# A change to a kernel

A Trainium2 kernel in Tile. Each change is traced through the code before it is run; then its result is given, and at the end why.

## The inputs

From the reference program:

~~~python
D_MODEL = 1024
BATCH = 1
SEQ = 1024
DEPTH = 2
N_A_LAYERS = DEPTH // 2
N_B_LAYERS = DEPTH - N_A_LAYERS
MLA_HEADS = 8
QK_NOPE = 128
QK_ROPE = 64
V_HEAD = 128
Q_LORA = 512
KV_LORA = 256
ROPE_THETA = 10000.0
DIFF_HEADS = 8
DIFF_HEAD = 64
DIFF_V = 2 * DIFF_HEAD
LAMBDA_STD = 0.1
D_FF = ((8 * D_MODEL // 3 + 255) // 256) * 256
EPS = 1e-6
Q_BLOCK = 128
NEG_INF = -1e30
kernel_name = "yoco_mla_diffattn_alibi_swiglu"
_drawn_inputs = setup_inputs
def setup_inputs(seed: int = 0) -> dict:
    key = jax.random.key(seed)
    ks = jax.random.split(key, 32)
    def w(k, shape, fan_in):
        return jax.random.normal(k, shape, jnp.float32) * (fan_in ** -0.5)
    def gain(k, shape):
        return 1.0 + 0.02 * jax.random.normal(k, shape, jnp.float32)
    nA, nB = N_A_LAYERS, N_B_LAYERS
    return {
        "x": jax.random.normal(ks[0], (BATCH, SEQ, D_MODEL), jnp.float32),
        "positions": jnp.broadcast_to(jnp.arange(SEQ, dtype=jnp.int32)[None, :], (BATCH, SEQ)),
        "attn_norm": gain(ks[1], (DEPTH, D_MODEL)),
        "ffn_norm": gain(ks[2], (DEPTH, D_MODEL)),
        "final_norm": gain(ks[3], (D_MODEL,)),
        "mla_w_dq": w(ks[4], (nA, D_MODEL, Q_LORA), D_MODEL),
        "mla_q_norm": gain(ks[5], (nA, Q_LORA)),
        "mla_w_uq": w(ks[6], (nA, Q_LORA, MLA_HEADS * (QK_NOPE + QK_ROPE)), Q_LORA),
        "mla_w_dkv": w(ks[7], (nA, D_MODEL, KV_LORA + QK_ROPE), D_MODEL),
        "mla_kv_norm": gain(ks[8], (nA, KV_LORA)),
        "mla_w_ukv": w(ks[9], (nA, KV_LORA, MLA_HEADS * (QK_NOPE + V_HEAD)), KV_LORA),
        "mla_w_o": w(ks[10], (nA, MLA_HEADS * V_HEAD, D_MODEL), MLA_HEADS * V_HEAD),
        "diff_kv_norm": gain(ks[11], (D_MODEL,)),
        "diff_w_k": w(ks[12], (D_MODEL, DIFF_HEADS * 2 * DIFF_HEAD), D_MODEL),
        "diff_w_v": w(ks[13], (D_MODEL, DIFF_HEADS * DIFF_V), D_MODEL),
        "diff_w_q": w(ks[14], (nB, D_MODEL, DIFF_HEADS * 2 * DIFF_HEAD), D_MODEL),
        "diff_lambda_q1": LAMBDA_STD * jax.random.normal(ks[15], (nB, DIFF_HEAD), jnp.float32),
        "diff_lambda_k1": LAMBDA_STD * jax.random.normal(ks[16], (nB, DIFF_HEAD), jnp.float32),
        "diff_lambda_q2": LAMBDA_STD * jax.random.normal(ks[17], (nB, DIFF_HEAD), jnp.float32),
        "diff_lambda_k2": LAMBDA_STD * jax.random.normal(ks[18], (nB, DIFF_HEAD), jnp.float32),
        "diff_subln": gain(ks[19], (nB, DIFF_V)),
        "diff_w_o": w(ks[20], (nB, DIFF_HEADS * DIFF_V, D_MODEL), DIFF_HEADS * DIFF_V),
        "ffn_w_gate_up": w(ks[21], (DEPTH, D_MODEL, 2 * D_FF), D_MODEL),
        "ffn_w_down": w(ks[22], (DEPTH, D_FF, D_MODEL), D_FF),
    }
def setup_inputs(seed=0):
    import zlib
    import numpy as np
    out = dict(_drawn_inputs(seed))
    spreads = {}
    factors = {'attn_norm': 4.331,
     'final_norm': 8.993,
     'mla_q_norm': 8.0,
     'mla_kv_norm': 8.0,
     'diff_kv_norm': 3.66,
     'diff_lambda_k2': 3.642,
     'diff_subln': 39.089,
     'ffn_norm': 8.0,
     'diff_lambda_q1': 3.07,
     'diff_lambda_k1': 4.261}
    for name, (base, spread) in spreads.items():
        noise = np.random.default_rng([zlib.crc32(name.encode()), seed]).standard_normal(out[name].shape)
        drawn = base * np.exp(spread * noise) if base else spread * noise
        out[name] = __import__('jax').numpy.asarray(drawn.astype(out[name].dtype))
    for name, factor in factors.items():
        out[name] = (out[name] * factor).astype(out[name].dtype)
    return out
~~~

## The kernel

This version passes the check below. Parts that the changes do not touch are left out, as marked.

~~~python
# ... lines 1 to 4 stand in the diff
from concourse import mybir
from concourse.masks import make_identity
from concourse._compat import with_exitstack
F32 = mybir.dt.float32
F32R = mybir.dt.float32r
I32 = mybir.dt.int32
AF = mybir.ActivationFunctionType
ALU = mybir.AluOpType
AX = mybir.AxisListType
PSUM = bass.MemoryType.PSUM
DRAM = bass.MemoryType.DRAM
P = 128
D = 1024
S = 1024
HF = 512
KT = D // P
HEADS = 8
# ... lines 22 to 25 left out
NQ = Q_LORA // P
NC_ = KV_LORA // P
ROPE_THETA = 10000.0
D_FF = 2816
NJ = D_FF // P
# ... lines 31 to 38 left out
def _parts(value, bits, n):
    out = []
    for _ in range(n):
        m, e = np.frexp(value)
        part = float(np.ldexp(np.trunc(np.ldexp(m, bits)), int(e) - bits))
# ... lines 44 to 46 left out
def _two_pi_parts():
# ... lines 48 to 50 left out
    for _ in range(8):
        unit = Fraction(2) ** grid
        part = (rest // unit) * unit
# ... lines 54 to 58 left out
def trunk(ctx: ExitStack, tc: tile.TileContext, A: dict, dbg: dict | None = None):
    nc = tc.nc
    dbg = dbg or {}
    def pool(name, bufs=1, stack=ctx, **kw):
        return stack.enter_context(tc.tile_pool(name=name, bufs=bufs, **kw))
    const = pool("const")
    dram = pool("dram", space=DRAM)
    mm = pool("mm", 3, space=PSUM)
    ident = const.tile([P, P], F32, name="ident")
# ... lines 68 to 73 left out
    def gain(which, k):
        c = GAINS[which] + k
        return gains[:, c : c + 1]
    rt = dict(reuse_waits="tile")
    o_hi = dram.tile([HEADS, P, S], F32R, name="o_hi")
    o_lo = dram.tile([HEADS, P, S], F32R, name="o_lo")
    h_spill = dram.tile([2, KT, P, HF], F32, name="h_spill")
    def bank(name="ps"):
        return mm.tile([P, HF], F32, name=name, tag="mm")
    def f32(ap):
        return ap.bitcast(F32)
    def move(dst, src):
        nc.sync.dma_start(out=f32(dst), in_=f32(src))
    def split(dst_hi, dst_lo, src, scale=1.0, sub=None):
        nc.scalar.activation(dst_hi, src, AF.Copy, scale=scale)
        if isinstance(scale, float) and scale == 1.0:
            (sub or nc.vector).tensor_tensor(dst_lo, src, f32(dst_hi), ALU.subtract)
        else:
            nc.vector.scalar_tensor_tensor(dst_lo, src, scale, f32(dst_hi), ALU.mult, ALU.subtract)
    def mm3(ps, parts):
        n = len(parts)
        for i, (lh, ll, rh, rl) in enumerate(parts):
# ... lines 96 to 99 left out
    def rsqrt(v, w):
        y, z, t = (small.tile([P, w], F32, name=n, tag=f"{n}{w}") for n in ("rsy", "rsz", "rst"))
        nc.vector.tensor_scalar(y.bitcast(I32), v.bitcast(I32), -0.5, 1597463007.0, ALU.mult, ALU.add)
        nc.vector.tensor_tensor(z, y, y, ALU.mult)
        nc.vector.tensor_tensor(z, z, v, ALU.mult)
        nc.vector.tensor_scalar(t, z, 0.375, -1.25, ALU.mult, ALU.add)
        nc.vector.tensor_tensor(t, t, z, ALU.mult)
        nc.vector.scalar_tensor_tensor(y, t, 1.875, y, ALU.add, ALU.mult)
        nc.vector.tensor_tensor(z, y, y, ALU.mult)
        nc.vector.tensor_tensor(z, z, v, ALU.mult)
        nc.vector.tensor_scalar(z, z, -0.5, 1.5, ALU.mult, ALU.add)
        nc.vector.tensor_tensor(y, y, z, ALU.mult)
        return y
    def mm3_steps(ps, parts, every):
        n = len(parts)
        for i, (lh, ll, rh, rl) in enumerate(parts):
            nc.tensor.matmul(ps, lhsT=lh, rhs=rh, start=i == 0, stop=False)
            nc.tensor.matmul(ps, lhsT=lh, rhs=rl, start=False, stop=False)
            nc.tensor.matmul(ps, lhsT=ll, rhs=rh, start=False, stop=i == n - 1)
# ... lines 119 to 154 stand in the diff
    l0 = ExitStack()
    keep = pool("keep", stack=l0)
    cqh = [[keep.tile([P, HF], F32R, name=f"cqh{k}{f}") for f in range(2)] for k in range(NQ)]
    cql = [[keep.tile([P, HF], F32R, name=f"cql{k}{f}") for f in range(2)] for k in range(NQ)]
    ckh = [[keep.tile([P, HF], F32R, name=f"ckh{k}{f}") for f in range(2)] for k in range(NC_)]
    ckl = [[keep.tile([P, HF], F32R, name=f"ckl{k}{f}") for f in range(2)] for k in range(NC_)]
    with tc.using_default_side("right"):
        late = pool("late", stack=l0)
# ... lines 163 to 167 left out
    right = ExitStack()
    with tc.using_default_side("right"):
        tmpa = pool("tmpa", 5, stack=right)
        tabs = pool("tabs", stack=right)
        wa_p = pool("wa", stack=right)
        xs = pool("xs", 8, stack=right)
    mm2 = pool("mm2a", 5, stack=right, space=PSUM)
    def trig_tables():
        w = S // 4
        c4 = tabs.tile([P, S], F32, name="c4")
        s4 = tabs.tile([P, S], F32, name="s4")
# ... lines 179 to 233 left out
    NA = 7
# ... lines 235 to 240 left out
    for k in range(KT):
        xt[k] = load_x(0, k)
        raw = wa_p.tile([P, NA * P], F32, name="war", tag="war", bufs=3)
# ... lines 244 to 253 left out
    for f in range(2):
        tok = slice(f * HF, (f + 1) * HF)
        acc = [mm2.tile([P, HF], F32, name="acc", tag="mm2") for _ in range(5)] + [bank() for _ in range(2)]
        norm = Norm(tmpa, D, adder=nc.gpsimd)
        for k in range(KT):
            if (f, k) == (0, 2):
                c4, s4, cs = trig_tables()
# ... lines 261 to 266 left out
            for n in range(NA):
                cols = slice(n * P, (n + 1) * P)
# ... lines 269 to 274 left out
        for which, dim, lo_n, n_t, dst_h, dst_l in (("q", Q_LORA, 0, NQ, cqh, cql), ("kv", KV_LORA, NQ, NC_, ckh, ckl)):
            norm = Norm(tmpa, dim, fast=f == 1)
# ... lines 277 to 297 left out
    for g in range(2):
        ws = []
        for i in range(2):
            raw = wa_p.tile([P, NQ * P], F32, name="wrr", tag="war", bufs=3)
# ... lines 302 to 310 left out
                ps = mm2.tile([P, HF], F32, name="psr", tag="mm2")
# ... lines 312 to 343 left out
    PAIRW = 2 * P
    wp = pool("w0", 2, stack=l0, **rt)
    qk = pool("qk0", 2, stack=l0, **rt)
    vp = pool("v0", 16, stack=l0, **rt)
    att = pool("att0", 2, stack=l0, **rt)
    scp = pool("sc0", 2, stack=l0, space=PSUM, **rt)
    tpp = pool("tp0", 1, stack=l0, space=PSUM, **rt)
    class Transposed:
        def __init__(self, pool_):
            self.pool, self.hi, self.lo = pool_, {}, {}
        def take(self, p, qt):
            qs = slice((qt % 2) * P, (qt % 2 + 1) * P)
            for g in range(0, qt + 1, 4):
                n = min(4, qt + 1 - g)
                if g not in self.hi:
                    self.hi[g] = self.pool.tile([P, 4, PAIRW], F32R, name="pth", tag="pth", bufs=3)
                    self.lo[g] = self.pool.tile([P, 4, PAIRW], F32R, name="ptl", tag="ptl", bufs=3)
# ... lines 361 to 365 left out
        def values(self, ps, vh, vl, c):
            last = 2 * c + 1
# ... lines 368 to 376 left out
    def weight(src, width, pool_):
        raw = pool_.tile([P, width], F32, name="wraw", tag=f"wraw{width}")
# ... lines 379 to 383 left out
    heads = {}
    def project0(h):
        st = heads.setdefault(h, {})
        def prep():
            st["wq"] = weight(A["wuqn"][h], NQ * P, wp)
            st["wk"] = weight(A["wuk"][h], NC_ * P, wp)
            for nm in ("q", "k"):
                for part in ("h", "l"):
                    st[nm + part] = qk.tile([P, S], F32R, name=nm + part, tag=nm + part)
            st["qr"] = qk.tile([P, S], F32R, name="qr", tag="qr")
            for part in range(4):
                move(st["qr"][part * 32 : (part + 1) * 32], qr_d[part, h])
        def proj(nm, f):
            tok = slice(f * HF, (f + 1) * HF)
            wh, wl = st["w" + nm]
            srch, srcl, n = (cqh, cql, NQ) if nm == "q" else (ckh, ckl, NC_)
            ps = bank("psp")
            yield from mm3_steps(ps, [(wh[:, k * P : (k + 1) * P], wl[:, k * P : (k + 1) * P], srch[k][f], srcl[k][f]) for k in range(n)], 2)
            split(st[nm + "h"][:, tok], st[nm + "l"][:, tok], ps)
# ... lines 403 to 421 left out
        st = heads[h]
        w = (qt + 1) * P
        q = slice(qt * P, (qt + 1) * P)
        ps = scp.tile([P, S], F32, name="sc", tag="sc")
# ... lines 426 to 442 left out
    def out0(h, c, tr):
        st, even = heads[h], heads[h - h % 2]
        ps = bank("pso")[:, :PAIRW]
# ... lines 446 to 450 left out
        cols = slice(c * PAIRW, (c + 1) * PAIRW)
        move(o_hi[h, :, cols], oh)
        move(o_lo[h, :, cols], ol)
    def attention(units, scores, out, project, att_pool, early, ahead, in_flight, score_us, chain_us, free_us, evac_us=1.6):
# ... lines 455 to 479 left out
        def fill():
# ... lines 481 to 487 left out
        scored, outs, trs, done = [], [], {}, set()
# ... lines 489 to 544 left out
        def do_out():
            nonlocal now
            o = outs[0]
            wait = next(o[3], "end")
# ... lines 549 to 553 left out
        with tc.manual_schedule(engines={mybir.EngineType.PE}):
            while True:
                can = [(f(), d) for f, d in ((can_score, do_score), (can_transpose, do_transpose), (can_out, do_out))]
                can = [(t, d) for t, d in can if t is not None]
# ... lines 558 to 560 left out
                elif budget:
                    fill()
                    now += 1.3
                elif can:
                    now = min(t for t, _ in can)
                else:
                    break
    units0 = [(h, qt) for h in range(HEADS) for qt in range(8)]
    attention(units0, scores0, out0, project0, att, 2, 3, 2, lambda qt: 0.27 * (qt + 1),
              lambda qt: 1.6 + 0.45 * (qt + 1), lambda qt: 0.9 + 0.28 * (qt + 1))
    l0.close()
    tail = ExitStack()
    xa = pool("xa", stack=tail, **rt)
# ... lines 574 to 581 stand in the diff
        def __init__(self, where, **names):
            self.where, self.names, self.turn = where, names, {}
        def tile(self, shape, dtype, name, tag, bufs=None):
            places = self.names[tag]
# ... lines 586 to 592 stand in the diff
        hp = pool(f"h{layer}", stack=body, **rt)
        z2 = pool(f"z2{layer}", stack=body, **rt)
        mm2 = pool(f"mmf{layer}", stack=body, space=PSUM, **rt)
        def zpool(place):
            return z1 if int(place[1:]) < 10 else z2
        tags = Tags(zpool, ss=("z10", "z11"), t=("z12", "z13"), r=("z9",), res=("z0", "z1", "z2", "z3"),
                    st=("z4", "z5", "z6", "z7"), s1=("z0", "z1", "z2"))
        def htile(n, f, name="h"):
            return hp.tile([P, HF], F32, name=name, tag=f"h{n}{f}")
        def xtile(i, s):
            where = xa if in_xa(i, s) else xb
# ... lines 604 to 618 stand in the diff
        for f in range(2):
            tok = slice(f * HF, (f + 1) * HF)
            ot = []
            for k in range(KT):
                a, b = xtile(5 * f + k // 4, k % 4)
                move(a, o_h[k, :, tok])
                move(b, o_l[k, :, tok])
                ot.append((a, b))
            norm = Norm(tags, D, fast=f == 1)
            for n in range(KT):
                ws = []
                for i in range(2):
                    r = raw(A[f"wo{layer}"][n, :, i * HF : (i + 1) * HF])
                    w = wtile()
                    split(*w, r)
                    ws.append(w)
                res = tags.tile([P, HF], F32, "res", "res")
                nc.sync.dma_start(out=res, in_=resid[f, n])
                ps = acc_a()
                mm3(ps, [(*(t[:, (k % 4) * P : (k % 4 + 1) * P] for t in ws[k // 4]), *ot[k]) for k in range(KT)])
                t = h[f][n] = htile(n, f)
                nc.vector.tensor_tensor(t, ps, res, ALU.add)
                nc.sync.dma_start(out=h_mid[f, n], in_=t)
                norm.add(t)
            norms.append(norm)
            if f == 0:
                r = norm.finish()
                for k in range(KT):
                    t = h[0][k]
                    nc.vector.scalar_tensor_tensor(t, t, gain(f"ffn{layer}", k), r, ALU.mult, ALU.mult)
# ... lines 649 to 658 stand in the diff
                return self.b[i]
            def sub(self, dst, a, b):
                w = self.np * P
                nc.gpsimd.tensor_tensor(dst[:, :w], a[:, :w], b[:, :w], ALU.subtract)
# ... lines 663 to 673 stand in the diff
                    elif j == 4:
                        src = self.sub(b(1), b(3), b(1))
                    elif j == 6:
# ... lines 677 to 685 stand in the diff
            wh, wl = cols.get(i)
            n = len(xs[i])
            for k, (xh, xl) in enumerate(xs[i]):
                c = slice(k * P, (k + 1) * P)
                nc.tensor.matmul(ps, lhsT=wh[:, c], rhs=xh, start=start and k == 0, stop=False, skip_group_check=not start)
                nc.tensor.matmul(ps, lhsT=wh[:, c], rhs=xl, start=False, stop=False, skip_group_check=not start)
                nc.tensor.matmul(ps, lhsT=wl[:, c], rhs=xh, start=False, stop=k == n - 1, skip_group_check=not start)
        def up(j):
            cols = Columns([A["wgu"][layer, j, :, b] for b in range(4)], 4)
            m = j % 2
            s1 = tags.tile([P, HF], F32, "s1", "s1") if j < 3 else htile(4 + m, 1, "s1")
            a = acc_a()
            product(a, 0, cols, x)
            nc.scalar.activation(s1, a, AF.Copy)
            yield
            b = bank("pb")
            product(b, 1, cols, x)
# ... lines 703 to 706 left out
            s2 = htile(m, 0, "s2")
            nc.scalar.activation(s2, a, AF.Copy)
            yield
            c = acc_c()
            product(c, 3, cols, x)
            s5 = htile(4 + m, 0, "s5")
            nc.scalar.activation(s5, c, AF.Copy)
            yield
            product(a, 4, cols, x, start=False)
            nc.vector.tensor_tensor(s5, s5, a, ALU.add)
            yield
            product(c, 5, cols, x, start=False)
            nc.vector.tensor_tensor(s2, s2, c, ALU.add)
            nc.vector.tensor_tensor(s2, s2, s1, ALU.mult)
            nc.sync.dma_start(out=act_d[j, 0], in_=s2)
            yield
            product(a, 6, cols, x, start=False)
            sg = htile(m, 1, "sg")
            nc.scalar.activation(sg, a, AF.Silu)
# ... lines 726 to 742 stand in the diff
            yield
            b = bank("pb")
            product(b, 1, cols, xs)
            add(h11, b)
            yield
            product(a, 2, cols, xs, start=False)
            add(h12, a)
            yield
            c = acc_c()
            product(c, 3, cols, xs)
            add(h22, c)
            yield
            product(a, 4, cols, xs, start=False)
            add(h22, a)
            yield
            product(c, 5, cols, xs, start=False)
            add(h12, c)
            yield
# ... lines 761 to 782 stand in the diff
            xs[i].append(t)
        r = norms[1].finish()
        ups = [up(j) for j in range(NJ)]
        for j in range(2):
            next(ups[j]), next(ups[j])
        for k in range(4):
            a21, a22 = h[1][k], h[1][k + 4]
            for t, kk in ((a21, k), (a22, k + 4)):
# ... lines 791 to 835 stand in the diff
            nc.sync.dma_start(out=A["dbg"][h], in_=f32(o_hi[h]))
        return
    dist_d = dram.tile([HEADS, P, S], F32, name="dist_d")
    lam = const.tile([P, 1], F32, name="lam")
    subg = const.tile([P, 1], F32, name="subg")
    def positions_and_lambda(z):
# ... lines 842 to 844 left out
        posq = const.tile([P, KT], I32, name="posq")
        nc.sync.dma_start(out=posq, in_=A["posq"])
        qhf, qlf = (const.tile([P, KT], F32, name="q" + part) for part in ("hi", "lo"))
        parts(posq, KT, (qhf, qlf))
        for c in range(2):
            posk = z.tile([P, HF], I32, name="posk", tag="z0")
            nc.sync.dma_start(out=posk, in_=A["positions"][0:1, c * HF : (c + 1) * HF].partition_broadcast(P))
            khf = z.tile([P, HF], F32, name="khi", tag="z1")
            klf = z.tile([P, HF], F32, name="klo", tag="z2")
            parts(posk, HF, (khf, klf))
            for qt in range(4 * c, 8):
# ... lines 856 to 858 left out
                nc.vector.tensor_scalar(dn[:, :w], khf[:, :w], qhf[:, qt : qt + 1], 65536.0, ALU.subtract, ALU.mult)
                nc.vector.tensor_scalar(d2[:, :w], klf[:, :w], qlf[:, qt : qt + 1], None, ALU.subtract)
                nc.vector.tensor_tensor(dn[:, :w], dn[:, :w], d2[:, :w], ALU.add)
                if qt // 4 == c:
                    nc.gpsimd.affine_select(
                        out=dn[:, w - P : w], in_=dn[:, w - P : w], pattern=[[-1, P]], base=0, channel_multiplier=1,
                        compare_op=ALU.is_ge, fill=NEG,
# ... lines 866 to 868 left out
        nc.sync.dma_start(out=lv[:, : 4 * 64], in_=A["lams"].partition_broadcast(P))
        ls, le = (const.tile([P, 2], F32, name=n) for n in ("ls", "le"))
        for i in range(2):
            pr = lv[:, 256 + 64 * i : 320 + 64 * i]
            nc.vector.tensor_tensor(pr, lv[:, 128 * i : 128 * i + 64], lv[:, 128 * i + 64 : 128 * i + 128], ALU.mult)
            nc.vector.tensor_reduce(ls[:, i : i + 1], pr, AX.X, ALU.add)
        nc.scalar.activation(le, ls, AF.Exp)
# ... lines 876 to 906 stand in the diff
        c = GAINS[which] + k0
        m = n // 2
        out = []
        for i in range(2):
            raw = z1.tile([P, HF], F32, name="wr", tag=f"z{i}")
            nc.sync.dma_start(out=raw, in_=src[:, i * HF : (i + 1) * HF])
            wh = z1.tile([P, HF], F32R, name="wh", tag=f"z{2 + 2 * t + i}")
            wl = z1.tile([P, HF], F32R, name="wl", tag=f"z{6 + 2 * t + i}")
            r3 = raw.rearrange("p (k c) -> p k c", k=m)
            g = gains[:, c + i * m : c + (i + 1) * m].unsqueeze(2).to_broadcast([P, m, width])
            nc.gpsimd.tensor_tensor(r3, r3, g, ALU.mult)
# ... lines 918 to 949 stand in the diff
                qa = qk.tile([P, HF], F32R, name="qa", tag="qs", bufs=12)
                qb = qk.tile([P, HF], F32R, name="qb", tag="qs", bufs=12)
                nc.scalar.activation(qa[a], ps[a], AF.Copy, scale=qscale)
                nc.vector.scalar_tensor_tensor(qb[a], ps[a], qscale, f32(qa[a]), ALU.mult, ALU.subtract)
# ... lines 954 to 959 stand in the diff
        def vproj(kt):
            f, c = kt // 4, slice((kt % 4) * P, (kt % 4 + 1) * P)
            ps = bank("psv")[:, :PAIRW]
            yield from mm3_steps(ps, [(hn1[f][k][0][:, c], hn1[f][k][1][:, c],
                                       *(t[:, (k % 2) * PAIRW : (k % 2 + 1) * PAIRW] for t in st["wv"][k // 2])) for k in range(KT)], 4)
            vh = vp.tile([P, PAIRW], F32R, name="vh", tag="vh")
            vl = vp.tile([P, PAIRW], F32R, name="vl", tag="vl")
# ... lines 967 to 975 stand in the diff
    def scores1(h, qt):
        st = heads[h]
        w = (qt + 1) * P
        slope = 2.0 ** -(h + 1)
        dn = att.tile([P, S], F32, name="dn", tag="dn")
        nc.sync.dma_start(out=dn[:, :w], in_=dist_d[qt, :, :w])
        q = slice((qt % 4) * P, (qt % 4 + 1) * P)
        pr = []
        for j in range(2):
            qa, qb = st["q"][j, qt // 4]
            ps = scp.tile([P, S], F32, name="sc", tag="sc")
# ... lines 987 to 1002 left out
    def out1(h, c, tr):
        st, even = heads[h], heads[h - h % 2]
        ps = bank("pso")[:, :PAIRW]
# ... lines 1006 to 1010 left out
        done = st.setdefault("chunks", set())
# ... lines 1012 to 1015 left out
        cols = slice(f * HF, (f + 1) * HF)
        o = st["o"][:, cols]
        norm = Norm(att, 2 * 64)
        norm.add(o)
        yield 2.5
        r = norm.finish()
        nc.vector.scalar_tensor_tensor(o, o, subg[:, 0:1], r, ALU.mult, ALU.mult)
        oh = att.tile([P, HF], F32R, name="oh", tag="os")
        ol = att.tile([P, HF], F32R, name="ol", tag="os")
        split(oh, ol, o, sub=nc.gpsimd)
        move(o_hi[h, :, cols], oh)
        move(o_lo[h, :, cols], ol)
    def order1(h):
        return range(8) if h % 2 == 0 or h == HEADS - 1 else range(7, -1, -1)
    attention([(h, qt) for h in range(HEADS) for qt in order1(h)], scores1, out1, project1, att, 2, 2, 1,
              lambda qt: 0.22 * (qt + 1), lambda qt: 4.6 + 1.0 * (qt + 1), lambda qt: 1.2 + 0.42 * (qt + 1))
    l1.close()
    if dbg.get("stop") == "att1":
# ... lines 1034 to 1045 stand in the diff
    k, cols = w.shape
    return w.reshape(k // P, P, cols // n, n).transpose(2, 1, 0, 3).reshape(cols // n, P, k // P * n)
def layout(inputs):
    i = {k: np.asarray(v) for k, v in inputs.items()}
    c = np.ascontiguousarray
    out = {}
    out["x"] = c(i["x"][0].T.reshape(KT, P, 2, HF).transpose(2, 0, 1, 3))
    out["positions"] = c(i["positions"])
    out["posq"] = c(i["positions"].reshape(KT, P).T)
    col = lambda g: g.reshape(-1, P).T
    out["gains"] = c(np.concatenate([
# ... lines 1057 to 1083 left out
def kernel(**inputs):
# ... lines 1085 to 1088 left out
    A = {n: nc.dram_tensor(n, a.shape, mybir.dt.from_np(a.dtype), kind="ExternalInput").ap() for n, a in arrays.items()}
    A["out"] = nc.dram_tensor("out", (2, KT, P, HF), F32, kind="ExternalOutput").ap()
# ... lines 1091 to 1095 left out
~~~

## The check

Each version is built for the chip and then run in the instruction-level simulator with its race detector on. The run must end, and the outputs must be finite and agree with the reference within bounds. A version can fail by a data race, a semaphore race, a deadlock, NaN or inf, wrong values, a read of memory that it has not written, or a refusal by the build. The simulator fills memory that was never written with NaN and refuses most reads of bytes that still belong to an earlier tile. Tile gives a tile its slot at its first write; tiles of one tag take their slots in the order in which the code first writes them, while other ready work may be reordered; a deadlock over slots is found when the kernel is built.

## Change 1, to the kernel above

~~~diff
--- before.py
+++ after.py
@@ -1,4 +1,5 @@
 from contextlib import ExitStack
+from itertools import chain
 import numpy as np
 import concourse.bass as bass
 import concourse.tile as tile
@@ -119,36 +120,39 @@
             if (i + 1) % every == 0 and i + 1 < n:
                 yield
     class Norm:
-        def __init__(self, tmp, dim, fast=False, adder=None, tag="t"):
-            self.tmp, self.dim, self.fast, self.ss, self.tag = tmp, dim, fast, None, tag
+        def __init__(self, tmp, dim, fast=False, adder=None, tag="t", bank=bank):
+            self.bank, self.tmp, self.dim, self.fast, self.ss, self.tag = bank, tmp, dim, fast, None, tag
             self.adder = adder or nc.vector
-        def add(self, src):
+        def add(self, src, adder=None):
             if self.ss is None:
                 self.ss = self.tmp.tile([P, HF], F32, name="ss", tag="ss", bufs=2)
                 nc.scalar.activation(self.ss, src, AF.Square)
             else:
                 sq = self.tmp.tile([P, HF], F32, name="sq", tag=self.tag)
                 nc.scalar.activation(sq, src, AF.Square)
-                self.adder.tensor_tensor(self.ss, self.ss, sq, ALU.add)
+                (adder or self.adder).tensor_tensor(self.ss, self.ss, sq, ALU.add)
         def finish(self, ahead=100):
             with tc.high_priority(offset=ahead):
-                return self._finish()
-        def _finish(self):
+                self.invert()
+                return self.spread()
+        def invert(self):
             n = HF // P
-            ps = bank("psn")
+            ps = self.bank("psn")
             for j in range(n):
                 nc.tensor.matmul(ps[:, 64 * j : 64 * j + 64], lhsT=self.ss[:, j * P : (j + 1) * P], rhs=ones, start=True, stop=True)
             v = small.tile([P, n], F32, name="ms", tag="ms")
             sums = ps.rearrange("p (j c) -> p j c", c=64)[:, :n, 0]
             nc.vector.tensor_scalar(v, sums, 1.0 / self.dim, EPS, ALU.mult, ALU.add)
-            y = rsqrt(v, n)
+            self.y = rsqrt(v, n)
+        def spread(self):
+            n = HF // P
             if self.fast:
-                r = bank("psr")
+                r = self.bank("psr")
                 for j in range(n):
-                    nc.tensor.matmul(r[:, j * P : (j + 1) * P], lhsT=y[:, j : j + 1].to_broadcast([P, P]), rhs=ident, start=True, stop=True)
+                    nc.tensor.matmul(r[:, j * P : (j + 1) * P], lhsT=self.y[:, j : j + 1].to_broadcast([P, P]), rhs=ident, start=True, stop=True)
                 return r
             rd = dram.tile([n, P], F32, name="rd")
-            nc.sync.dma_start(out=rd.rearrange("j p -> p j"), in_=y)
+            nc.sync.dma_start(out=rd.rearrange("j p -> p j"), in_=self.y)
             r = self.tmp.tile([P, HF], F32, name="rms", tag="r", bufs=2)
             nc.sync.dma_start(out=r, in_=rd.rearrange("(o j) p -> o (j p)", o=1).partition_broadcast(P))
             return r
@@ -574,8 +578,8 @@
     z1 = pool("z1", stack=tail, **rt)
     act_d = dram.tile([NJ, 2, P, HF], F32, name="act_d")
     h_mid = dram.tile([2, KT, P, HF], F32, name="h_mid")
-    GROUPS = ((0, 1, 2), (3, 4, 5), (6, 7, 8), (9, 10))
-    SLOTS = (0, 1, 2, 3, 0, 1, 2, 3, 0, 1, 0)
+    GROUPS = ((0, 1), (2, 3, 4), (5, 6, 7), (8, 9, 10))
+    SLOTS = (0, 1, 2, 3, 0, 1, 2, 3, 0, 1, 2)
     def in_xa(i, s):
         return s >= 2 or i == 0
     class Tags:
@@ -586,7 +590,7 @@
             i = self.turn[tag] = self.turn.get(tag, -1) + 1
             place = places[i % len(places)]
             return self.where(place).tile(shape, dtype, name=name, tag=place)
-    def block_tail(layer, o_h, o_l, resid, last, side_work=None):
+    def block_tail(layer, o_h, o_l, resid, last, side_work=None, ahead=None, meanwhile=None):
         body = ExitStack()
         xb = pool(f"xb{layer}", stack=body, **rt)
         wp = pool(f"wf{layer}", 8, stack=body, **rt)
@@ -604,15 +608,15 @@
             return [where.tile([P, HF], F32R, name=f"x{part}", tag=f"x{i}{s}{part}") for part in "hl"]
         def wtile():
             return [wp.tile([P, HF], F32R, name="w" + part, tag="w" + part, bufs=8) for part in "hl"]
-        def raw(src, np_=4):
+        def raw(src=None, np_=4):
             t = wp.tile([P, HF], F32, name="wr", tag="wr", bufs=7)
             if src is not None:
                 nc.sync.dma_start(out=t[:, : np_ * P], in_=src)
             return t
         def acc_a():
             return mm2.tile([P, HF], F32, name="pa", tag="pa", bufs=3)
-        def acc_c():
-            return mm2.tile([P, HF], F32, name="pc", tag="pc", bufs=2)
+        def acc_c(name="pc"):
+            return mm2.tile([P, HF], F32, name=name, tag="pc", bufs=2)
         h = [[None] * KT for _ in range(2)]
         x = [[None] * 4 for _ in range(7)]
         norms = []
@@ -649,10 +653,9 @@
                     x[k // 4][k % 4] = xtile(k // 4, k % 4)
                     split(*x[k // 4][k % 4], t)
         class Columns:
-            MADE = (0, 1, 3, 2, 4, 5, 6)
-            def __init__(self, srcs, np_):
-                self.srcs, self.np, self.made, self.forms = srcs, np_, 0, [None] * 7
-                self.b = [None] * 4
+            def __init__(self, srcs, np_, order=(0, 1, 3, 2, 4, 5, 6), kept=()):
+                self.srcs, self.np, self.order, self.kept = srcs, np_, iter(order), kept
+                self.forms, self.b = [None] * 7, [None] * 4
             def block(self, i):
                 if self.b[i] is None:
                     self.b[i] = raw(self.srcs[i], self.np)
@@ -663,11 +666,10 @@
                 return dst
             def get(self, i):
                 while self.forms[i] is None:
-                    j = self.MADE[self.made]
-                    self.made += 1
+                    j = next(self.order)
                     b = self.block
                     if j == 3:
-                        self.t = raw(None)
+                        self.t = raw()
                         src = self.sub(self.t, b(1), b(0))
                     elif j == 2:
                         src = self.sub(self.t, b(3), self.t)
@@ -677,9 +679,9 @@
                         src = self.sub(self.t, b(2), self.t)
                     else:
                         src = b({0: 0, 1: 2, 5: 3}[j])
-                    w = slice(0, self.np * P)
-                    hi, lo = wtile()
-                    split(hi[:, w], lo[:, w], src[:, w])
+                    w = self.np * P
+                    hi, lo = (t[:, :w] for t in (self.kept[j]() if j in self.kept else wtile()))
+                    split(hi, lo, src[:, :w])
                     self.forms[j] = hi, lo
                 return self.forms[i]
         def product(ps, i, cols, xs, start=True):
@@ -726,17 +728,19 @@
             nc.vector.tensor_tensor(s5, s5, sg, ALU.mult)
             nc.sync.dma_start(out=act_d[j, 1], in_=s5)
             yield
+        def wd(g, n, *how):
+            p0, np_ = GROUPS[g][0], len(GROUPS[g])
+            return Columns([A["wd"][layer, n, :, b, p0 : p0 + np_, :].rearrange("p k c -> p (k c)") for b in range(4)], np_, *how)
+        def add(t, ps):
+            nc.vector.tensor_tensor(t, t, ps, ALU.add)
         def down(g, n, xs):
-            p0, np_ = GROUPS[g][0], len(GROUPS[g])
-            cols = Columns([A["wd"][layer, n, :, b, p0 : p0 + np_, :].rearrange("p k c -> p (k c)") for b in range(4)], np_)
+            cols = wd(g, n)
             if g == 0:
                 for f in range(2):
                     for m in (n, n + 4):
                         h[f][m] = htile(m, f)
                         nc.sync.dma_start(out=h[f][m], in_=h_mid[f, m])
             h11, h12, h21, h22 = h[0][n], h[0][n + 4], h[1][n], h[1][n + 4]
-            def add(t, ps):
-                nc.vector.tensor_tensor(t, t, ps, ALU.add)
             a = acc_a()
             product(a, 0, cols, xs)
             add(h11, a)
@@ -761,22 +765,102 @@
             product(a, 6, cols, xs, start=False)
             add(h21, a)
             yield
+        def down_last(g, xs):
+            norms = [Norm(tags, D, fast=True, bank=acc_c) for _ in range(2)]
+            kept = []
+            for n in range(4):
+                own = {i: lambda i=i: xtile(2 * n + i // 6, 3) for i in (4, 6)} if n < 3 else ()
+                cols = wd(g, n, (3, 0, 5, 2, 1, 4, 6), own)
+                kept.append(cols)
+                h11, h12, h21, h22 = h[0][n], h[0][n + 4], h[1][n], h[1][n + 4]
+                c = acc_c()
+                product(c, 3, cols, xs)
+                add(h22, c)
+                a = acc_a()
+                product(a, 0, cols, xs)
+                add(h11, a)
+                product(c, 5, cols, xs, start=False)
+                add(h12, c)
+                product(a, 2, cols, xs, start=False)
+                add(h12, a)
+                norms[0].add(h12, nc.gpsimd)
+                add(h21, a)
+                add(h22, a)
+                b = bank("pb")
+                product(b, 1, cols, xs)
+                add(h11, b)
+                norms[0].add(h11, nc.gpsimd if n < 3 else None)
+                cols.get(6)
+            banks = {}
+            def second(n, i):
+                if i == 4:
+                    banks[n] = acc_a()
+                product(banks[n], i, kept[n], xs, start=i == 4)
+            def done(n, i, adder=None):
+                t = h[1][n + 4 if i == 4 else n]
+                add(t, banks[n])
+                norms[1].add(t, adder)
+            with tc.manual_schedule(engines={mybir.EngineType.PE, mybir.EngineType.DVE}):
+                second(0, 4), second(1, 4)
+                norms[0].invert()
+                done(0, 4, nc.gpsimd)
+                done(1, 4, nc.gpsimd)
+                second(2, 4), second(0, 6)
+                done(2, 4, nc.gpsimd)
+                first = last(0, h[0], norms[0].spread(), raw)
+                second(1, 6)
+                done(0, 6, nc.gpsimd)
+                next(first)
+                second(3, 4)
+                done(1, 6, nc.gpsimd)
+                next(first)
+                second(2, 6)
+                done(3, 4, nc.gpsimd)
+                next(first)
+                second(3, 6)
+                done(2, 6, nc.gpsimd)
+                next(first)
+                done(3, 6)
+                next(first)
+                fill = meanwhile() if meanwhile is not None else iter(())
+                next(fill, None), next(fill, None)
+                next(first)
+                norms[1].invert()
+                next(fill, None), next(fill, None)
+                next(first)
+                r = norms[1].spread()
+                for _ in chain(first, fill):
+                    pass
+            for _ in last(1, h[1], r, raw):
+                pass
         def sums(a11, a12, a21, a22, s1, s2, s4, eng):
             eng[0].tensor_tensor(s1, a21, a22, ALU.add)
+            yield
             eng[0].tensor_tensor(s2, s1, a11, ALU.subtract)
+            yield
             eng[1].tensor_tensor(a21, a11, a21, ALU.subtract)
+            yield
             eng[1].tensor_tensor(s4, a12, s2, ALU.subtract)
-            return [a11, a12, s2, s1, a21, s4, a22]
+            yield
         stage_sets = [[f"z{i}" for i in range(7)], [f"z{i}" for i in range(7, 14)]]
         staged = {}
-        def stage(p, places=None):
-            if places is None:
-                places = stage_sets[0]
-                stage_sets.reverse()
-            t = [(hp if q[0] == "h" else zpool(q)).tile([P, HF], F32, name="stg", tag=q) for q in places]
+        def stage(p):
+            stage_sets.reverse()
+            t = [zpool(q).tile([P, HF], F32, name="stg", tag=q) for q in stage_sets[0]]
             for i, (f, j) in enumerate(((0, 2 * p), (0, 2 * p + 1), (1, 2 * p), (1, 2 * p + 1))):
                 nc.sync.dma_start(out=t[i], in_=act_d[j, f])
-            staged[p] = sums(*t, (nc.gpsimd, nc.gpsimd))
+            a11, a12, a21, a22, s1, s2, s4 = t
+            staged[p] = [a11, a12, s2, s1, a21, s4, a22]
+            yield from sums(*t, (nc.gpsimd, nc.gpsimd))
+        def prepare(xs, free, pairs):
+            for p in free:
+                yield from stage(p)
+                for i in range(7):
+                    place(xs, p, i)
+                    if i % 2:
+                        yield
+            for p in pairs:
+                yield from stage(p)
         def place(xs, p, i, sub=None):
             t = xtile(i, SLOTS[p])
             split(*t, staged[p][i], sub=sub)
@@ -791,45 +875,44 @@
                 nc.vector.scalar_tensor_tensor(t, t, gain(f"ffn{layer}", kk), r, ALU.mult, ALU.mult)
             s1, s2 = (tags.tile([P, HF], F32, "st", "st") for _ in range(2))
             a11, a12 = h[0][k], h[0][k + 4]
-            forms = sums(a11, a12, a21, a22, s1, s2, a12, (nc.vector, nc.gpsimd))
+            forms = [a11, a12, s2, s1, a21, a12, a22]
+            for _ in sums(a11, a12, a21, a22, s1, s2, a12, (nc.vector, nc.gpsimd)):
+                pass
             for i in range(2, 7):
                 x[i][k] = xtile(i, k)
                 split(*x[i][k], forms[i], sub=nc.vector if i < 4 else nc.gpsimd)
         for j in range(NJ):
             if j == 6 and side_work is not None:
                 side_work(z1)
-            if j == NJ - 2:
-                stage(0), stage(1), stage(2, ("h20", "h60", "h21", "h61", "h30", "h70", "h31"))
+            if j == NJ - 8:
+                side = chain(*(stage(p) for p in GROUPS[0]))
             xs = [[] for _ in range(7)]
             done = 2 if j < 2 else 0
             for _ in ups[j]:
+                if j >= NJ - 8 and done % 2:
+                    next(side, None)
                 if j == NJ - 1:
                     for p in GROUPS[0]:
                         place(xs, p, done)
                 done += 1
-        norms = [Norm(tags, D, fast=True) for _ in range(2)]
-        for g in range(len(GROUPS)):
+        for g in range(len(GROUPS) - 1):
             after = [[] for _ in range(7)]
-            more = GROUPS[g + 1] if g + 1 < len(GROUPS) else ()
+            taken = [SLOTS[p] for p in GROUPS[g]]
+            free = [p for p in GROUPS[g + 1] if SLOTS[p] not in taken]
+            more = [p for p in GROUPS[g + 1] if p not in free]
+            side = prepare(after, free, more)
             for n in range(4):
-                if n == 1 and more:
-                    stage(more[0])
-                    for i in range(7):
-                        place(after, more[0], i, nc.gpsimd)
-                    for p in more[1:]:
-                        stage(p)
                 i = 0
                 for _ in down(g, n, xs):
+                    next(side, None)
                     if n == 3:
-                        for p in more[1:]:
+                        for p in more:
                             place(after, p, i)
                     i += 1
-                if not more:
-                    for f in range(2):
-                        for m in (n, n + 4):
-                            norms[f].add(h[f][m])
             xs = after
-        last(h, [norm.finish() for norm in norms])
+        if ahead is not None:
+            ahead()
+        down_last(len(GROUPS) - 1, xs)
         return body
     if dbg.get("stop") == "att0":
         for h in range(HEADS):
@@ -876,31 +959,6 @@
         nc.vector.tensor_tensor(lam, le[:, 0:1], le[:, 1:2], ALU.subtract)
         nc.vector.tensor_scalar(lam, lam, LAMBDA_INIT, None, ALU.add)
         nc.vector.tensor_scalar(subg, gain("sub", 0), 1.0 - LAMBDA_INIT, None, ALU.mult)
-    hn1 = [[None] * KT for _ in range(2)]
-    def last0(h, rs):
-        places = [(i, s) for i in range(7) for s in (2, 3)] + [(0, 0), (0, 1)]
-        for f in range(2):
-            for k in range(KT):
-                nc.sync.dma_start(out=h_spill[f, k], in_=h[f][k])
-        for f in range(2):
-            for k in range(KT):
-                t = z1.tile([P, HF], F32, name="hnt", tag=f"z{k % 4}")
-                nc.vector.tensor_tensor(t, h[f][k], rs[f], ALU.mult)
-                i, s = places[8 * f + k]
-                hn1[f][k] = [xa.tile([P, HF], F32R, name="a" + part, tag=f"x{i}{s}{part}") for part in "hl"]
-                split(*hn1[f][k], t, sub=nc.gpsimd if k % 2 else nc.vector)
-    block_tail(0, o_hi, o_lo, A["x"], last0, positions_and_lambda).close()
-    if dbg.get("stop") == "l0":
-        nc.sync.dma_start(out=A["dbg"], in_=h_spill.rearrange("f k p t -> k p f t"))
-        tail.close()
-        return
-    l1 = ExitStack()
-    qk = pool("qk1", 4, stack=l1, **rt)
-    vp = pool("v1", 10, stack=l1, **rt)
-    att = pool("att1", 2, stack=l1, **rt)
-    scp = pool("sc1", 2, stack=l1, space=PSUM, **rt)
-    tpp = pool("tp1", 1, stack=l1, space=PSUM, **rt)
-    heads.clear()
     turn1 = [0]
     def weight1(src, which, k0, n, width):
         t = turn1[0] = 1 - turn1[0]
@@ -918,32 +976,84 @@
             split(wh, wl, raw)
             out.append((wh, wl))
         return out
+    hn1 = [[None] * KT for _ in range(2)]
+    def project_weight(nm, h):
+        return weight1(A["wd" + nm][h], "kvd" if nm == "k" else "attn1", 0, KT, P)
+    first1 = {}
+    def ahead0():
+        for nm in "kq":
+            first1[nm] = project_weight(nm, 0)
+    def part(w, f, k):
+        return (*(t[:, (k % 4) * P : (k % 4 + 1) * P] for t in w[k // 4]), *hn1[f][k])
+    def both(f):
+        for nm in "kq":
+            first1[nm, f] = bank("psp")
+        for k in range(KT):
+            for nm in "kq":
+                lh, ll, rh, rl = part(first1[nm], f, k)
+                ps = first1[nm, f]
+                nc.tensor.matmul(ps, lhsT=lh, rhs=rh, start=k == 0, stop=False)
+                nc.tensor.matmul(ps, lhsT=lh, rhs=rl, start=False, stop=False)
+                nc.tensor.matmul(ps, lhsT=ll, rhs=rh, start=False, stop=k == KT - 1)
+            yield
+    def last0(f, h, r, tmp):
+        places = [(i, 2) for i in (0, 1, 2, 3, 5)] + [(0, 0), (0, 1), (6, 3)] + [(i, 3) for i in range(6)] + [(4, 2), (6, 2)]
+        waiting = []
+        def low():
+            k, hi, lo, t = waiting.pop()
+            (nc.gpsimd if f and k % 2 else nc.vector).tensor_tensor(lo, t, f32(hi), ALU.subtract)
+        for k in range(KT):
+            nc.sync.dma_start(out=h_spill[f, k], in_=h[k])
+            t = tmp()
+            nc.vector.tensor_tensor(t, h[k], r, ALU.mult)
+            i, s = places[8 * f + k]
+            hi, lo = hn1[f][k] = [xa.tile([P, HF], F32R, name="a" + part, tag=f"x{i}{s}{part}") for part in "hl"]
+            nc.scalar.activation(hi, t, AF.Copy)
+            if waiting:
+                low()
+            waiting.append((k, hi, lo, t))
+            yield
+        low()
+    block_tail(0, o_hi, o_lo, A["x"], last0, positions_and_lambda, ahead0, lambda: both(0)).close()
+    if dbg.get("stop") == "l0":
+        nc.sync.dma_start(out=A["dbg"], in_=h_spill.rearrange("f k p t -> k p f t"))
+        tail.close()
+        return
+    l1 = ExitStack()
+    qk = pool("qk1", 4, stack=l1, **rt)
+    vp = pool("v1", 10, stack=l1, **rt)
+    att = pool("att1", 2, stack=l1, **rt)
+    scp = pool("sc1", 2, stack=l1, space=PSUM, **rt)
+    tpp = pool("tp1", 1, stack=l1, space=PSUM, **rt)
+    heads.clear()
     def project1(h):
         st = heads.setdefault(h, {})
         slope = 2.0 ** -(h + 1)
         qscale = DIFF_SCALE / slope
         def prep(nm):
-            st["w" + nm] = weight1(A["wd" + nm][h], "kvd" if nm == "k" else "attn1", 0, KT, P)
+            st["w" + nm] = project_weight(nm, h) if h else first1[nm]
             if nm == "k":
                 st["k"] = [qk.tile([P, S], F32R, name="ks", tag="ks", bufs=4) for _ in range(2)]
             else:
                 st["q"] = {}
-        def accumulate(nm, f):
-            w = st["w" + nm]
+        def proj(nm, f):
             ps = bank("psp")
-            yield from mm3_steps(ps, [(*(t[:, (k % 4) * P : (k % 4 + 1) * P] for t in w[k // 4]), *hn1[f][k]) for k in range(KT)], 2)
-            return ps
-        def projk(f):
+            yield from mm3_steps(ps, [part(st["w" + nm], f, k) for k in range(KT)], 2)
+            use[nm](ps, f)
+        def both_use(f):
+            if f == 1:
+                yield from both(1)
+            for nm in "kq":
+                use[nm](first1[nm, f], f)
+        def usek(ps, f):
             tok = slice(f * HF, (f + 1) * HF)
-            ps = yield from accumulate("k", f)
             a, b = slice(0, 64), slice(64, 128)
             k1, k2 = st["k"]
             nc.scalar.activation(k1[a, tok], ps[a], AF.Copy)
             nc.scalar.activation(k2[b, tok], ps[b], AF.Copy)
             nc.vector.tensor_tensor(k1[b, tok], ps[a], f32(k1[a, tok]), ALU.subtract)
             nc.vector.tensor_tensor(k2[a, tok], ps[b], f32(k2[b, tok]), ALU.subtract)
-        def projq(f):
-            ps = yield from accumulate("q", f)
+        def useq(ps, f):
             for j in range(2):
                 a = slice(64 * j, 64 * j + 64)
                 o = slice(64 - 64 * j, 128 - 64 * j)
@@ -954,6 +1064,7 @@
                 move(qa[o], qa[a])
                 move(qb[o], qb[a])
                 st["q"][j, f] = (qa, qb)
+        use = {"k": usek, "q": useq}
         def vprep():
             st["wv"] = [w for i in range(2) for w in weight1(A["wdv"][h // 2, i], "kvd", 4 * i, 4, PAIRW)]
             st.setdefault("vh", {}), st.setdefault("vl", {})
@@ -967,9 +1078,12 @@
             split(vh, vl, ps)
             st["vh"][kt], st["vl"][kt] = vh, vl
         fs = (0, 1) if order1(h)[0] == 0 else (1, 0)
+        qk_tasks = [(0, lambda: prep("k"))] + [(4, lambda f=f: proj("k", f)) for f in range(2)]
+        qk_tasks += [(0, lambda: prep("q"))] + [(4, lambda f=f: proj("q", f)) for f in fs]
+        if h == 0:
+            qk_tasks = [(0, lambda: prep("k")), (0, lambda: prep("q")), (1, lambda: both_use(0)), (9, lambda: both_use(1))]
         return {
-            "qk": [(0, lambda: prep("k")), (4, lambda: projk(0)), (4, lambda: projk(1)), (0, lambda: prep("q"))]
-            + [(4, lambda f=f: projq(f)) for f in fs],
+            "qk": qk_tasks,
             "v0": [(0, vprep)] + [(2, lambda k=k: vproj(k)) for k in range(4)],
             "v1": [(2, lambda k=k: vproj(k)) for k in range(4, 8)],
         }
@@ -1034,12 +1148,11 @@
         for h in range(HEADS):
             nc.sync.dma_start(out=A["dbg"][h], in_=f32(o_hi[h]))
         return
-    def last1(h, rs):
+    def last1(f, h, r, tmp):
         for k in range(KT):
-            for f in range(2):
-                t = h[f][k]
-                nc.vector.scalar_tensor_tensor(t, t, gain("final", k), rs[f], ALU.mult, ALU.mult)
-                nc.sync.dma_start(out=A["out"][f, k], in_=t)
+            nc.vector.scalar_tensor_tensor(h[k], h[k], gain("final", k), r, ALU.mult, ALU.mult)
+            nc.sync.dma_start(out=A["out"][f, k], in_=h[k])
+            yield
     block_tail(1, o_hi, o_lo, h_spill, last1).close()
     tail.close()
 def _columns(w, n):
~~~

### Trace

1. The diff, in order.
- `chain` import.
- `Norm`: per-instance `bank`, per-call `adder`, and `finish` split into `invert` and `spread`.
- `GROUPS`/`SLOTS`: groups of 2, 3, 3, 3.
- `raw` default argument and `acc_c` name.
- `Columns`: `order` and `kept`.
- `wd` and `add` hoisted; new `down_last`, its second part under a manual PE and DVE order.
- `sums`, `stage`, `prepare` become generators stepped as `side`.
- `weight1` moved; `ahead0`, `both`, per-half `last0`, `project1` for head 0, and `last1`.

2. Names. `bank=bank` is a default evaluated in the class body, where the enclosing function's `bank` already exists. `self.bank("psn")` on `acc_c` fits `acc_c(name="pc")`. The `part` in the `last0` comprehension has its own scope. `turn1`, `weight1` and `hn1` are defined before `block_tail(0, ...)` runs. In `own`, `n` is late-bound, but `cols.get(6)` runs the lambdas within the same trip, so `n` is right.

3. Slots of x. Group 0 uses slots 0, 1; group 1 (p2, p3, p4) uses 2, 3, 0; group 2 (p5, p6, p7) uses 1, 2, 3; group 3 (p8, p9, p10) uses 0, 1, 2. `free` is p2, p3, then p5, then p8, each in a slot that the running group does not read. `after[i]` receives the free pairs first and `more` next, which is ascending, so `k` in `product` matches `p0 + k`.

4. `staged[p]` is set before the sums are emitted. Can `place` read unfinished sums? `stage` yields 4 times and a free pair's placing 3 times. Group 0's side work is 7+7+4 = 18 yields; the others are 7+4+4 = 15. `down` yields 7 per `n`, so 22 `next(side, None)` calls precede the first `place(after, p, i)` at `n == 3`. For pairs 0 and 1, 8 yields are needed; j = 14..20 gives 3 odd values of `done` each, 21 in all. Both have margin.

5. Staging tiles. `reverse()` comes first, so p0 takes z7–z13, p1 takes z0–z6, and so on alternately. p2 is fully placed before p4 restages z7–z13; p5 before p7; p8 before p10. At j ≥ 14, `up` writes no z tile (`s1` uses z tags only for j < 3). `act_d` pairs 0 and 1 come from j = 0..3. No tag is asked for while a later-coded read holds it.

6. `Columns` order (3, 0, 5, 2, 1, 4, 6). Form 3 makes `t = b1 - b0`; 0 and 5 read untouched b0 and b3; 2 makes `t = b3 - t`; 1 reads b2; 4 overwrites b1 after its use in 3; 6 makes `b2 - t` with t still form 2. The values match the old order.

7. Sums in `down_last`. The old chain gives h11 = M0+M1, h12 = M0+M2+M3+M5, h22 = M0+M2+M4+M3, h21 = M0+M2+M4+M6. The new one adds M0+M2 to h12, h21 and h22, then `second(n, 4)` gives M4 to h22, and the same bank with M6 added gives M4+M6 to h21. The totals agree. Each norm gets 8 adds, each after its half-tile is final.

8. Is a bank overwritten before it is read? `done(n, 4)` precedes `second(n, 6)` for n = 0, 1, 2 and 3, so the read is coded before the accumulating write and Tile orders them. `pa` has 3 slots: banks 0, 1, 2; `second(3, 4)` follows `done(0, 6)`, which frees bank 0. On DVE that `done` needs only `second(0, 6)`, earlier on PE. This closes without a cycle.

9. `pc`, 2 slots: psn0, r0, psn1, r1. When `norms[1].spread()` is traced, `first` has been stepped 7 times, so k = 7 still reads r0. psn1 is free once its sums are read; and even if r1 had to take r0's slot, the k = 7 multiply on DVE does not depend on r1. PE would wait, but DVE goes on.

10. `hn1` against x and kept weights. `own` uses (0..5, slot 3); slot 3 was last read in group 2. For f = 0 `last0` writes (0, 1, 2, 3, 5; slot 2), (0,0), (0,1), (6,3): forms 0, 1, 2, 3, 5 are consumed in the first loop, and (6,3) is not in `own`. Forms 4 and 6 of group 3, still live, are untouched. For f = 1 it writes (0..5, 3), (4,2), (6,2), after every `second`. All lie in `xa`, which outlives `body`.

11. Does `both(0)` read a low part before it is written? `low()` lags one trip. Five `next(first)` calls give lo 0..3; fill reads k = 0, 1. The sixth gives lo 4; fill reads 2, 3. After the seventh, `chain(first, fill)` finishes `first`, its trailing `low()` included, before k = 4..7. Writers come first throughout. In layer 1, `iter(())` and 8 yields of `last1` keep `next(first)` from running out.

12. Early weights. `ahead0` takes z0–z9 after the last placing; the final norms are fast and use z10–z13 only, so z9 is not requested for `rms`. The weights sit in `z1`, on `tail`, and survive `body` closing. `turn1` keeps the alternation.

13. `mm` banks. `both(0)` holds two of three until `both_use(0)`; nothing else in that stretch takes one. `both_use(1)` sets its own two after those are used. The step counts 1 and 9 equal yields plus one, as 4 does for `proj`. The body of `fill` is left out; the task forms are the same as existing ones.

14. Legality. `gpsimd` sees only SBUF (`ss`, `sq`, `t`, `hi`, `lo`). r is the single PSUM tensor input in each DVE multiply, as the Trainium skill requires on its PSUM page. PSUM remains 3 + 5 banks.

15. Manual order across PE and DVE. The norm matmul of `norms[1].invert()` needs `ss` from `done(3, 6)`, earlier on DVE; `spread` needs `y`, earlier on DVE; the `both` matmuls need hi and lo from earlier trips. Each cross wait points backwards in code order.

16. No fault was found. The riskiest access is the write of `hn1` into x tags while group 3 still reads forms 4 and 6; the `places` list in `last0` closes it. What remains is hidden builder handling of two engines under manual order. The forecast is that the version passes.

Verdict before the run: it passes the check (chance of passing: 83 in 100).

### Result

The version passed the check.

## Why change 1 passed

A near version deadlocked:

~~~text
DeadlockException: Deadlock detected!
Tile wr_11445 (needed by I-11446, InstDMACopy from kernel.py::970) is waiting for a slot of tag 'z0' of pool 'z1' (bufs=1); all of that tag's slots are held by wr_11431.
Tile wh_11433 (needed by I-11436, InstActivation from kernel.py::89) is waiting for a slot of tag 'z4' of pool 'z1' (bufs=1); all of that tag's slots are held by wh_10654.
Tile wr_11452 (needed by I-11453, InstDMACopy from kernel.py::970) is waiting for a slot of tag 'z1' of pool 'z1' (bufs=1); all of that tag's slots are held by wr_11438.
[cut]
~~~

From that version to this one:

~~~diff
--- before.py
+++ after.py
@@ -121,6 +121,6 @@
                 yield
     class Norm:
-        def __init__(self, tmp, dim, fast=False, adder=None, tag="t"):
-            self.tmp, self.dim, self.fast, self.ss, self.tag = tmp, dim, fast, None, tag
+        def __init__(self, tmp, dim, fast=False, adder=None, tag="t", bank=bank):
+            self.bank, self.tmp, self.dim, self.fast, self.ss, self.tag = bank, tmp, dim, fast, None, tag
             self.adder = adder or nc.vector
         def add(self, src, adder=None):
@@ -138,5 +138,5 @@
         def invert(self):
             n = HF // P
-            ps = bank("psn")
+            ps = self.bank("psn")
             for j in range(n):
                 nc.tensor.matmul(ps[:, 64 * j : 64 * j + 64], lhsT=self.ss[:, j * P : (j + 1) * P], rhs=ones, start=True, stop=True)
@@ -148,5 +148,5 @@
             n = HF // P
             if self.fast:
-                r = bank("psr")
+                r = self.bank("psr")
                 for j in range(n):
                     nc.tensor.matmul(r[:, j * P : (j + 1) * P], lhsT=self.y[:, j : j + 1].to_broadcast([P, P]), rhs=ident, start=True, stop=True)
@@ -616,6 +616,6 @@
         def acc_a():
             return mm2.tile([P, HF], F32, name="pa", tag="pa", bufs=3)
-        def acc_c():
-            return mm2.tile([P, HF], F32, name="pc", tag="pc", bufs=2)
+        def acc_c(name="pc"):
+            return mm2.tile([P, HF], F32, name=name, tag="pc", bufs=2)
         h = [[None] * KT for _ in range(2)]
         x = [[None] * 4 for _ in range(7)]
@@ -767,5 +767,5 @@
             yield
         def down_last(g, xs):
-            norms = [Norm(tags, D, fast=True) for _ in range(2)]
+            norms = [Norm(tags, D, fast=True, bank=acc_c) for _ in range(2)]
             kept = []
             for n in range(4):
~~~

The easiest place to break is where the second half's norm is taken inside the manual PE and DVE order. At that point `both(0)` has opened two of the three `mm` banks, and they stay open until `both_use(0)`. Six `next(first)` calls have been made, so the multiplies for k = 6 and 7 still have to read the first half's r.

With `norms = [Norm(tags, D, fast=True) for _ in range(2)]` that r was the third `mm` bank. `psn` of `norms[1].invert()` then had no slot. It needed the k = 7 multiply to finish, but that multiply comes after the norm's own `tensor_scalar` in the DVE order, and the `tensor_scalar` reads `psn`.

`bank=acc_c` moves `psn` and `psr` to tag `pc`, which has two slots. The first `psn` is already read, so the second has room.

The printed lines of the message name only `z1` tags. `wh_10654`, in `z4`, is likely the early k weight, which the unfinished `both(0)` and, after it, `both(1)` still had to read; the `wr` waits follow from it. The PSUM pair lies outside those lines, so this link is likely rather than shown. The rule, that a tile waits for a freed slot of its tag while manual order holds the queue, comes from the code and the message.

On a chip. No chip run of this version is shown, and a pass in the simulator leaves that open.

The trace in hindsight. The forecast was right. Steps 9 and 13 decided it: the two `pc` slots serve the norms, while "`both(0)` holds two of three until `both_use(0)`". Step 15 counted data waits only; the slot wait for the second `psn` is closed by step 9, though the trace did not set out what the `mm` pool would have done. Recounted: 18 and 15 side yields against 22 calls, and six `next(first)` calls before `norms[1].invert()`. Step 13 rested on the left-out body of `fill`; the pass settles that doubt and the doubt of step 16 about two engines under manual order.

To carry over. When work that holds PSUM banks open is interleaved into a manually ordered stretch, count the live tiles of each tag at every new allocation there, and check that the reader which frees a slot does not come later in the fixed order than the work waiting for it.
